# A change to a kernel

A Trainium2 kernel in raw Bass. Each change is traced through the code before it is run; then its result is given, and at the end why.

## The inputs

From the reference program:

~~~python
D_MODEL = 1024
BATCH = 1
SEQ = 512
DEPTH = 2
CHUNK = 64
HGRN_BLOCK = 16
SB_BLOCK = 128
N_EVEN = (DEPTH + 1) // 2
N_ODD = DEPTH // 2
A_HEADS = 4
A_DK = 128
A_DV = 128
A_QK = A_HEADS * A_DK
A_V = A_HEADS * A_DV
B_HEADS = 4
B_HD = 128
B_WIDTH = B_HEADS * B_HD
P_EVEN = 2 * A_QK + 2 * A_V + 3 * B_WIDTH
MIX_EVEN = A_V + B_WIDTH
C_HEADS = 8
C_DQK = 64
C_DV = 128
C_QK = C_HEADS * C_DQK
C_V = C_HEADS * C_DV
C_CONV = 4
P_ODD = 2 * C_QK + 2 * C_V + 2 * C_HEADS
FFN_DIM = 2816
FFN_CONV = 3
EPS = 1e-6
DEPTH_2 = 1
HEAD_DIM = 64
N_HEADS = D_MODEL // HEAD_DIM
N_HEADS_A = N_HEADS // 2
N_HEADS_B = N_HEADS - N_HEADS_A
DILATED_CONFIGS = ((128, 1), (512, 4), (2048, 16))
BLOCK = 128
KV_RANK = D_MODEL // 8
IDX_HEADS = 8
IDX_DIM = 64
IDX_SCALE = (IDX_HEADS * IDX_DIM) ** -0.5
TOPK_MAX = 256
D_FF = -(-8 * D_MODEL // (3 * 256)) * 256
D_IN = sum(SPLITS)
_drawn_inputs = setup_inputs
def setup_inputs(seed=0):
    out = dict(first_inputs(seed))
    for name, value in second_inputs(seed + 1).items():
        if name != "x":
            out[name + "_2"] = value
    return out
def setup_inputs(seed=0):
    import zlib
    import numpy as np
    out = dict(_drawn_inputs(seed))
    spreads = {}
    factors = {'norm_mix_g': 4.187,
     'norm_ffn_g': 4.337,
     'hgrn_norm_g': 7.382,
     'odd_conv_b': 7.48,
     'odd_norm_g': 8.0,
     'ffn_conv_b': 5.152,
     'b_ada_2': 3.361,
     'g_attn_2': 3.771,
     'kv_norm_g_2': 8.0,
     'g_ffn_2': 8.0,
     'g_final_2': 2.791}
    for name, (base, spread) in spreads.items():
        noise = np.random.default_rng([zlib.crc32(name.encode()), seed]).standard_normal(out[name].shape)
        drawn = base * np.exp(spread * noise) if base else spread * noise
        out[name] = jnp.asarray(drawn.astype(out[name].dtype))
    for name, factor in factors.items():
        out[name] = (out[name] * factor).astype(out[name].dtype)
    return out
~~~

## The kernel

This version passes the check below. Parts that the changes do not touch are left out, as marked.

~~~python
from contextlib import ExitStack
import numpy as np
import concourse.bass as bass
from concourse import mybir
F32 = mybir.dt.float32
F32R = mybir.dt.float32r
U8 = mybir.dt.uint8
ALU = mybir.AluOpType
ACT = mybir.ActivationFunctionType
ds = bass.ds
P = 128
D = 1024
T = 512
KT = D // P
NTB = T // P
FF = 2816
FT = FF // P
# ... lines 18 to 26 left out
COLS = [("ada_b", 144), ("norm_mix_g", 16), ("norm_ffn_g", 16), ("hgrn_g", 4),
        ("oconv_w", 32), ("oconv_b", 8), ("onorm_g", 8), ("fconv_w", 132), ("fconv_b", 44),
        ("final_g", 8), ("g_attn", 8), ("kv_g", 1), ("g_ffn", 8), ("g_final", 8), ("eps", 1), ("gate_b", 2)]
COL = {}
# ... lines 31 to 37 left out
          ("attn_in", 16, (5, 5, 3, 3)), ("attn_out", 8, (2, 2, 2, 2)), ("ffn2", 44, (11, 11, 11, 11)),
          ("down2", 24, (2, 2, 2, 2))]
N0, G0 = {}, {}
NCHUNK = 0
_g = (1, 1, 1, 1)
for _name, _n, _u in PHASES:
    N0[_name], G0[_name] = NCHUNK, _g
    NCHUNK += _n
    _g = tuple(a + b for a, b in zip(_g, _u))
ADA_EARLY = 16
ADA_SLOTS = 4
WARM = (1, 1, 2, 14)
DOWN = (8, 8, 6)
OFF_I = [0, 512, 1024, 896]
OFF_J = [896, 1024, 512, 0]
BANK_I = [(0, 0), (1, 0), (2, 0), (1, 384)]
BANK_J = [(1, 384), (2, 0), (1, 0), (0, 0)]
def slopes():
    s = 2.0 ** (-8.0 * (np.arange(N_HEADS, dtype=np.float32) + 1.0) / N_HEADS)
    return [float(v) for v in s[0::2]], [float(v) for v in s[1::2]]
SLOPE_A, SLOPE_B = slopes()
PAIR_J = [[(1, 384), (2, 0), (1, 0), (0, 0)], [(4, 384), (2, 256), (4, 0), (3, 0)]]
SCORE_ORDER = [(0, 3), (1, 3), (0, 1), (1, 2), (0, 2), (1, 1), (0, 0), (1, 0)]
PIECES = [((0, 0, 0),), ((0, 1, 0), (0, 3, 384)), ((1, 0, 0),), ((1, 1, 0), (1, 3, 384)), ((0, 2, 0), (1, 2, 256))]
IDX_SCALE = 512.0 ** -0.5
GW = 40
HALF = T // 2
PAIR = 40
# ... lines 66 to 71 stand in the diff
         ("neg", 128), ("zero", 128), ("dist", 512), ("logmult", 512), ("sel", 1024), ("selcol", 64)]
CST = {}
NCONST = 0
for _name, _n in CONST:
    CST[_name] = NCONST
    NCONST += _n
NMASK = 11
def constants():
    p = np.arange(128)[:, None]
    f = np.arange(128)[None, :]
    c = np.zeros((128, NCONST), np.float32)
    c[:, CST["ident"]:][:, :128] = (p == f)
    c[:, CST["ones"]:][:, :128] = 1.0
    c[:, CST["neg_incl"]:][:, :128] = -(p >= f).astype(np.float32)
    c[:, CST["neg_ones"]:][:, :128] = -1.0
    c[:, CST["after"]:][:, :128] = (f > p)
    c[:, CST["neg"]:][:, :128] = NEG
    u = np.arange(512)[None, :]
    dist = p + 384 - u
    c[:, CST["dist"]:][:, :512] = dist
    mult = (dist >= 0) * ((dist <= 128).astype(int) + (dist % 4 == 0) + (dist % 16 == 0))
    c[:, CST["logmult"]:][:, :512] = np.where(mult > 0, np.log(np.maximum(mult, 1)), NEG)
    for h in range(8):
        c[:, CST["selcol"] + 9 * h] = 1.0
        c[h, CST["sel"] + 128 * h:CST["sel"] + 128 * h + 128] = 1.0
        c[32 + h, CST["sel"] + 128 * h:CST["sel"] + 128 * h + 128] = 1.0
    m = np.zeros((128, NMASK, 128), np.float32)
    x = (p ^ f) * (f > p)
# ... lines 100 to 118 left out
def build(nc, x_in, wstream, adastream, c_in, cols_in, const_in, mask_in, gatew_in, wuk_in, wuv_in, out):
    with ExitStack() as ctx:
# ... lines 121 to 124 left out
        X = sb("x_res", [P, KT, T])
# ... lines 126 to 136 left out
        sqt = sb("sq_tile", [P, 2, T])
# ... lines 138 to 144 left out
        M = [ctx.enter_context(nc.psum_tensor(f"mix{i}", [P, T], F32)) for i in range(4)]
        normps = M[2]
        rstdps = M[3]
        def const(name, n=128, rows=P):
            return cst[0:rows, CST[name]:CST[name] + n]
        def col(name, i=0, n=1):
            return cols[:, ds(COL[name] + i, n)]
# ... lines 152 to 251 left out
        bc_half = sem("rstd_bcast_half")
# ... lines 253 to 258 left out
        rstd_bc = sem("rstd_bcast")
# ... lines 260 to 268 left out
        out_done = sem("out_done")
        S = {}
        def sig(name):
            if name not in S:
                S[name] = sem(name)
            return S[name]
# ... lines 275 to 280 left out
        def _(sp):
            for m in range(2):
                sp.dma_start(X[:, 2 * m:2 * m + 2, :], x_in[:, 2 * m:2 * m + 2, :]).then_inc(x_loaded[m], 16)
            def ada(a, slot):
                sp.wait_ge(ada_used, a - ADA_SLOTS + 1)
                sp.dma_start(ada_raw[:, slot, :], adastream[ds(a, 1)].rearrange("a p n -> p (a n)")).then_inc(ada_loaded[slot], 16)
            def weights(n, slot, wait):
                if wait:
                    sp.wait_ge(w_split, n - RAW + 1)
                sp.dma_start(raw[:, slot, :], wstream[ds(n, 1)].rearrange("a p n -> p (a n)")).then_inc(raw_loaded[slot], 16)
            early(sp, 0)
            for n in range(RAW):
                weights(n, n, False)
            early(sp, 1)
            early(sp, 2)
            for n in range(RAW, 2 * RAW):
                weights(n, n % RAW, True)
                early(sp, n + 1)
            for k in range(5, KT):
                early(sp, k)
            def ahead(begin, end, group):
                with sp.Fori(begin, end) as b:
                    for u in range(4):
                        weights(4 * b + 2 * RAW + u, u % RAW, True)
                        if group is not None:
                            ada(4 * b + 4 * (group - begin) + u, u % ADA_SLOTS)
            ahead(0, 2, 4)
            ahead(2, 3, None)
            ahead(3, 4, 6)
            ahead(4, 5, None)
            ahead(5, 7, 7)
            for u in range(2):
                weights(32 + u, u % RAW, True)
                ada(36 + 2 * u, (36 + 2 * u) % ADA_SLOTS)
                ada(37 + 2 * u, (37 + 2 * u) % ADA_SLOTS)
            for u in range(2, 8):
                weights(32 + u, u % RAW, True)
            ahead(9, 24, 10)
            ahead(24, 34, None)
            sp.wait_ge(h_ready, KT * 5)
            ahead(34, 45, 25)
            first = 4 * 45 + 2 * RAW
            with sp.Fori(0, (NCHUNK - first) // 4) as b:
                for u in range(4):
# ... lines 325 to 332 stand in the diff
        def _(pool):
            def split_at(n, it, u, wait):
                s = u % SPL
                pool.wait_ge(raw_loaded[u % RAW], 16 * (4 // RAW) * it + 16 * (u // RAW) + 16)
                if wait:
                    pool.wait_ge(pe_done, n - SPL + 1)
                    pool.tensor_tensor(pgate[:], pgate[:], pgate[:], ALU.mult)
                pool.tensor_scalar(whi[s][:], raw[:, u % RAW, :], 1.0, 0.0, ALU.mult, ALU.add).then_inc(w_hi_done, 1)
                pool.wait_ge(w_hi_done, n + 1)
                pool.tensor_tensor(wlo[s][:], raw[:, u % RAW, :], whi[s][:].bitcast(F32), ALU.subtract).then_inc(w_split, 1)
            pool.memset(pgate[:], 0.0).then_inc(sig("pool_gate"), 1)
            pool.wait_ge(sig("pool_gate"), 1)
            for u in range(4):
                split_at(u, 0, u, u >= SPL)
            with pool.Fori(1, NCHUNK // 4) as b:
                for u in range(4):
# ... lines 349 to 354 stand in the diff
                pe.matmul(out_ap, w_h, r_h, start=first, stop=False)
                pe.matmul(out_ap, w_h, r_l, start=False, stop=False)
                return pe.matmul(out_ap, w_l, r_h, start=False, stop=last)
            def tile_chunk(n, s, bank, uses):
                pe.wait_ge(w_split, n + 1)
                pe.wait_ge(gfree[bank], uses)
                for k in range(KT):
                    mm = three(G[bank][:], whi[s][:, k * P:(k + 1) * P], wlo[s][:, k * P:(k + 1) * P],
                               Hhi[:, k, :], Hlo[:, k, :], k == 0, k == KT - 1)
                mm.then_inc(pe_done, 1)
            def token_body(n, s0, uses, between=None):
                for u in range(4):
                    if u and between is not None:
                        between(u)
                    s = (s0 + u) % SPL
                    pe.wait_ge(w_split, n + u + 1)
                    for j in range(NTB):
                        if u == 0:
                            pe.wait_ge(gfree[j], uses[j])
                        for kk in range(2):
                            k = 2 * u + kk
                            a, b = Hhi[:, k, j * P:(j + 1) * P], Hlo[:, k, j * P:(j + 1) * P]
                            wh, wl = whi[s][:, kk * T:(kk + 1) * T], wlo[s][:, kk * T:(kk + 1) * T]
                            pe.matmul(G[j][:], a, wh, start=(k == 0), stop=False)
                            pe.matmul(G[j][:], a, wl, start=False, stop=False)
                            mm = pe.matmul(G[j][:], b, wh, start=False, stop=(k == KT - 1))
                    mm.then_inc(pe_done, 1)
            def first_tiles(phase, fill, count=2, before={}):
# ... lines 383 to 405 left out
            def tiles(phase, bodies, done=0, wide=2):
                if done == 0 and phase in FILL:
# ... lines 408 to 413 left out
                if bodies > first:
                    with pe.Fori(first, bodies) as i:
                        for u in range(4):
                            tile_chunk(4 * i + N0[phase] + 4 * done + u, (N0[phase] + u) % SPL, u, i + G0[phase][u] + done)
# ... lines 418 to 434 left out
            def keep_warm(n, bank=M[0]):
                for _ in range(n):
                    pe.matmul(bank[:, 0:256], const("ones"), cst[:, 0:256], start=True, stop=True)
            borders = [0]
            def partial_sums(c0, tile, first, last, blocks=range(NTB)):
                for j in blocks:
                    mm = pe.matmul(normps[:, c0 + j:c0 + j + 1], tile[:, j * P:(j + 1) * P], const("ones")[:, 0:1],
                                   start=first and j == 0, stop=last, skip_group_check=True)
                return mm
            def norm_scale(r):
                borders[0] += 1
                pe.wait_ge(sq_added, KT * r + KT - 1)
                partial_sums(0, sqacc, True, False)
                c0, last = 0, sqt[:, 1, :]
                if r == 4:
                    pe.wait_ge(gsq_added, KT)
                    c0, last = 8, work[:, 1, :]
                    partial_sums(c0, work[:, 2, :], False, False)
                keep_warm(WARM[0])
                pe.wait_ge(sq_half, borders[0])
                partial_sums(c0, last, False, True, (0, 1))
                if r == 4:
                    pe.wait_ge(gsq_ready, KT)
                else:
                    pe.wait_ge(sq_ready, KT * (r + 1))
                partial_sums(c0, last, False, True, (2, 3)).then_inc(norm_sum, 1)
                keep_warm(WARM[1])
            def token_rows(ps, c0, blocks=range(NTB)):
                for j in blocks:
                    mm = pe.matmul(ps[:, j * P:(j + 1) * P], rst[:, c0 + j:c0 + j + 1].broadcast_to([P, P]), const("ident"),
                                   start=True, stop=True)
                return mm
            def bcast(ps, count, c0=0):
                pe.wait_ge(rstd_ready, count)
                token_rows(ps, c0).then_inc(rstd_bc, 1)
            bc = [0]
            def norm(r):
                norm_scale(r)
                c0 = 8 if r == 4 else 0
                bc[0] += 1
                pe.wait_ge(rstd_ready, bc[0])
                token_rows(M[0], c0, (0, 1)).then_inc(bc_half, 1)
                token_rows(rstdps, c0, (2, 3, 0, 1)).then_inc(rstd_bc, 1)
                if r == 4:
                    pe.wait_ge(sq_ready, KT * (r + 1))
                    partial_sums(0, sqt[:, 1, :], False, True).then_inc(norm_sum, 1)
                elif r != 6:
                    keep_warm(WARM[2], M[1])
            pe.wait_ge(sig("ones_set"), 1)
            for _ in range(WARM[3]):
                pe.matmul(M[0][:, 0:256], sqacc[:, 0:P], sqacc[:, 0:256], start=True, stop=True)
            pe.wait_ge(sq_added, KT - 1)
            for j in range(NTB):
                mm = pe.matmul(normps[:, j:j + 1], XN[:, 0, j * P:(j + 1) * P], sqacc[:, 0:1], start=j == 0, stop=True, skip_group_check=True)
            mm.then_inc(norm_sum, 1)
            pe.wait_ge(const_in_sem, 16)
            bc[0] += 1
            bcast(rstdps, bc[0])
            keep_warm(4)
            def stick_z(h):
                if h == 0:
                    for u in (2, 3):
                        pe.wait_ge(gfree[u], G0["even_out"][u])
                    pe.wait_ge(sig("lvl_copied"), 26)
                if h == 1:
                    pe.wait_ge(sig("hgrn_y"), 4)
                if h == 3:
                    pe.wait_ge(sig("stick_evict"), 1)
                for u in range(2):
                    pe.wait_ge(gfree[u], G0["even_in"][u] + (6 + h if h < 2 else 9))
                def product(f, i):
                    return pe.matmul(stick_bank(f, i), PT[:, 4 + f, i * P:(i + 1) * P], PT[:, f, i * P:T],
                                     start=not (i == 3 or (f == 2 and i == 2)), stop=True, skip_group_check=True)
# ... lines 508 to 515 left out
            def stick_r(h, tiles_, done):
# ... lines 517 to 526 left out
                if done:
                    mm.then_inc(sig(done), 1)
# ... lines 529 to 580 left out
            def scan_squares(h):
# ... lines 582 to 584 left out
                for j in range(NTB):
                    mm = pe.matmul(M[1][:, 4 * h + j:4 * h + j + 1], sqt[:, h % 2, j * P:(j + 1) * P], const("ones")[:, 0:1], start=True, stop=True)
                mm.then_inc(sig("hgrn_ss"), 1)
            def scan_spread(h):
# ... lines 589 to 593 left out
                token_rows(M[h % 3], 4 * h).then_inc(sig("hgrn_bc"), 1)
# ... lines 595 to 697 left out
            def msquares(h):
                pe.matmul(M[0][0:8, :], head_row(h), sqt[:, h % 2, :], start=False, stop=True, tile_position=(0, 0),
# ... lines 700 to 777 left out
            def index_logits(h):
# ... lines 779 to 783 left out
                if h == 1:
                    pe.wait_ge(sig("wi_ready"), 1)
                    pe.wait_ge(sig("x_normed"), KT)
# ... lines 787 to 801 left out
            for j in range(NTB):
                mm = pe.matmul(normps[:, j:j + 1], sqt[:, 0, j * P:(j + 1) * P], const("ones")[:, 0:1], start=True, stop=True)
# ... lines 804 to 809 left out
            bcast(rstdps, bc[0])
# ... lines 811 to 898 left out
        def _(dve):
# ... lines 900 to 914 left out
            def residual(n, m, bank, gate):
                dve.wait_ge(pe_done, n + 1)
                dve.scalar_tensor_tensor(out=X[:, ds(m, 1), :].rearrange("p a t -> p (a t)"), in0=G[bank][:], scalar=modv[:, ds(gate + m, 1)],
                                         in1=X[:, ds(m, 1), :].rearrange("p a t -> p (a t)"), op0=ALU.mult, op1=ALU.add).then_inc(gfree[bank], 1)
            def last_residual(n, m, bank, gate):
                dve.wait_ge(pe_done, n + 1)
                for half, done in ((slice(0, HALF), last_half), (slice(HALF, T), gfree[bank])):
                    dve.scalar_tensor_tensor(out=X[:, m, half], in0=G[bank][:, half], scalar=modv[:, gate + m:gate + m + 1],
                                             in1=X[:, m, half], op0=ALU.mult, op1=ALU.add).then_inc(done, 1)
            def inverse_rms(n, src):
                dve.wait_ge(rms_ready, src)
                return dve.reciprocal(rst[:, 0:n], rms[:, 0:n])
            def ready(ins):
                ins.then_inc(rstd_ready, 1)
                inverses_done[0] += 1
            def spread():
                diags[0] += 1
                dve.wait_ge(rstd_bc, diags[0])
            rms_n = [0]
            borders = [0]
            def border_inverses(c0):
                borders[0] += 1
                rms_n[0] += 1
                dve.wait_ge(rms_ready, rms_n[0])
                ready(dve.reciprocal(rst[:, c0:c0 + 4], rms[:, c0:c0 + 4]))
                dve.wait_ge(bc_half, borders[0])
            def norm(r, fill, g, shift_scale, first_gain=None):
# ... lines 942 to 947 left out
                border_inverses(0 if first_gain is None else 8)
                def scaled(k, part=slice(0, T), done=t_ready, bank=rstdps):
                    dve.scalar_tensor_tensor(out=work[:, k % 4, part], in0=X[:, k, part], scalar=a[:, k:k + 1], in1=bank[:, part],
                                             op0=ALU.mult, op1=ALU.mult).then_inc(done, 1)
# ... lines 952 to 956 left out
                scaled(0, slice(0, HALF), t_half, M[0])
                spread()
                scaled(0, slice(HALF, T))
# ... lines 960 to 964 left out
                if first_gain is not None:
                    rms_n[0] += 1
                    ready(inverse_rms(4, rms_n[0]))
            for bank in range(4):
                dve.memset(rms[:, bank:bank + 1], 0.0).then_inc(gfree[bank], 1)
# ... lines 970 to 972 left out
            def first_modulation(k):
                dve.wait_ge(ada_first[k], 16)
                for u, m in ((0, k), (1, KT + k)):
                    product_sum(ada_early[:, 2 * k + u, :], C1, col("ada_b", m), modv[:, m:m + 1])
                dve.wait_ge(ada_used, 2 * k + 2)
                dve.scalar_tensor_tensor(out=acol[:, k:k + 1], in0=modv[:, KT + k:KT + k + 1], scalar=1.0,
                                         in1=col("norm_mix_g", k), op0=ALU.add, op1=ALU.mult).then_inc(sig("first_gain"), 1)
# ... lines 980 to 982 left out
            def first_scaled(k):
                dve.tensor_tensor(XN[:, k, :], X[:, k, :], rstdps[:], ALU.mult).then_inc(sig("first_scaled"), 1)
# ... lines 985 to 992 left out
            rms_n[0] += 1
            ready(inverse_rms(4, rms_n[0]))
# ... lines 995 to 1011 left out
            def stick_p(h):
# ... lines 1013 to 1015 left out
                for b, (part, bank) in enumerate(stick_parts(h)):
                    if h == 2 and b == 2:
                        dve.wait_ge(sig("stick_abs"), 1)
                    ins = dve.scalar_tensor_tensor(out=PP[h % 2][:, part], in0=bank, scalar=0.0, in1=E1[h % 3][:, part],
                                                   op0=ALU.max, op1=ALU.add)
                link(ins)
                for i in range(NTB):
                    o = slice(OFF_I[i], OFF_I[i] + P)
                    ins = dve.tensor_tensor(PP[h % 2][:, o], PP[h % 2][:, o], const("after"), ALU.mult)
# ... lines 1025 to 1085 left out
            for h in range(4):
                dve.wait_ge(sig("hgrn_bc"), h + 1)
                dve.scalar_tensor_tensor(out=PT[:, 8 + h, :], in0=PT[:, 8 + h, :], scalar=col("hgrn_g", h), in1=M[h % 3][:],
                                         op0=ALU.mult, op1=ALU.mult).then_inc(sig("hgrn_y"), 1)
            stick_mask(0)
            dve.wait_ge(sig("hgrn_y"), 4)
            for h in range(4):
                dve.tensor_tensor(PT[:, 8 + h, :], PT[:, 8 + h, :], PT[:, 16 + h, :], ALU.mult).then_inc(sig("mix_out"), 1)
            early_ada(7, 1)
            stick_p(1)
            early_ada(8, 0)
            def stick_low(k, src):
                dve.wait_ge(hhi_ready, KT * 1 + k + 1)
                dve.tensor_tensor(Hlo[:, k, :], src, Hhi[:, k, :].bitcast(F32), ALU.subtract).then_inc(h_ready, 1)
            stick_p(2)
            stick_p(3)
            stick_mask(1)
            stick_low(0, PT[:, 8, :])
            stick_low(1, PT[:, 9, :])
            stick_mask(2)
            stick_low(2, PT[:, 10, :])
            stick_low(3, PT[:, 11, :])
            stick_low(4, PT[:, 0, :])
            stick_low(5, SETS[1][0][:])
            stick_mask(3)
            stick_low(6, SETS[2][0][:])
            early_ada(8, 1)
            stick_low(7, SETS[3][0][:])
            early_ada(9, 0)
            early_ada(9, 1)
            def normed_x(r, g, bank=rstdps, done=False):
                if not done:
                    border_inverses(0)
                    dve.scalar_tensor_tensor(out=X[:, 0, 0:HALF], in0=X[:, 0, 0:HALF], scalar=g[:, 0:1], in1=M[0][:, 0:HALF],
                                             op0=ALU.mult, op1=ALU.mult)
                spread()
# ... lines 1122 to 1128 stand in the diff
                dve.wait_ge(mod_added, gate // 4 - 1)
                for m in range(KT - 1):
                    residual(N0[phase] + m, m, m % 4, gate)
                    add_square_prev(r, m)
                last_residual(N0[phase] + KT - 1, KT - 1, 3, gate)
            def add_square_prev(r, m):
                dve.wait_ge(sq_ready, KT * r + m + 1)
                dve.wait_ge(sq_added, KT * r + m)
                dve.tensor_tensor(sqacc[:], sqacc[:], sqt[:, m % 2, :], ALU.add).then_inc(sq_added, 1)
            def clear_squares():
                dve.memset(sqacc[:], 0.0).then_inc(sq_added, 1)
            clear_squares()
            residual_tiles("even_out", 1, 16)
            norm(1, 2, col("norm_ffn_g", 0, 8), (24, 32))
            def ffn(phase, f, conv, group=None, turn=0, c=None, groups=11):
                def bodies(begin, end, ada):
                    with dve.Fori(begin, end) as i:
                        for jj in range(2):
                            if ada:
                                ada_chunks(i + group, i + turn, (2 * jj, 2 * jj + 1), c)
                            y = work[:, jj, :]
                            if conv is not None:
                                dve.wait_ge(y_ready, 2 * i + FT * f + jj + 1)
                                dve.scalar_tensor_tensor(out=y[:, 1:T], in0=G[2 * jj][:, 0:T - 1], scalar=cols[:, ds(2 * i + conv + FT + jj, 1)],
                                                         in1=y[:, 1:T], op0=ALU.mult, op1=ALU.add).then_inc(sig("tap"), 1)
                                dve.wait_ge(sig("tap"), 2 * i + FT * f + jj + 1)
                                dve.scalar_tensor_tensor(out=y[:, 2:T], in0=G[2 * jj][:, 0:T - 2], scalar=cols[:, ds(2 * i + conv + jj, 1)],
                                                         in1=y[:, 2:T], op0=ALU.mult, op1=ALU.add).then_inc(gfree[2 * jj], 1)
# ... lines 1157 to 1189 left out
            norm(2, 3, col("norm_mix_g", 8, 8), (48, 56))
# ... lines 1191 to 1195 left out
            with dve.Fori(0, 2) as i:
                link.inside(i, 8)
                for u in range(4):
                    y = QK[:, ds(4 * i + u, 1), :].rearrange("p a t -> p (a t)")
                    dve.wait_ge(sig("oy"), 4 * i + u + 1)
                    for tap in range(3):
                        ins = dve.scalar_tensor_tensor(out=y[:, tap + 1:T], in0=G[u][:, 0:T - 1 - tap],
# ... lines 1203 to 1259 left out
            def gated(h):
                dve.wait_ge(sig("mnum"), h + 1)
                dve.wait_ge(sig("og_out"), h + 1)
                dve.scalar_tensor_tensor(out=NUM[:, h, :], in0=NUM[:, h, :], scalar=col("onorm_g", h), in1=OG[:, h, :],
# ... lines 1264 to 1323 left out
            norm(3, 5, col("norm_ffn_g", 8, 8), (72, 80))
            ffn("ffn1", 1, COL["fconv_w"] + 66, 25, 21, C2, 11)
            down("down1", 4, 88, gain=True)
            norm(7, 6, col("g_attn", 0, 8), (96, 104), first_gain=col("final_g", 0, 8))
            normed_x(4, col("final_g", 0, 8), bank=M[1], done=True)
# ... lines 1329 to 1332 left out
            for h in range(8):
# ... lines 1334 to 1336 left out
                for j in range(NTB):
# ... lines 1338 to 1340 left out
                    else:
                        ins = dve.scalar_tensor_tensor(out=SC[:, seg(j)], in0=Z[h % 2][:, seg(j)], scalar=w, in1=SC[:, seg(j)],
# ... lines 1343 to 1345 left out
            rms_n[0] += 1
            ready(inverse_rms(4, rms_n[0]))
# ... lines 1348 to 1364 left out
            link(dve.tensor_tensor(T2[:, 5, :], T2[:, 5, :], rstdps[:], ALU.mult))
            dve.tensor_scalar(T2[:, 5, :], T2[:, 5, :], col("kv_g"), None, ALU.mult).then_inc(sig("ckv_n"), 1)
# ... lines 1367 to 1371 left out
            def bias(g):
# ... lines 1373 to 1375 left out
                else:
                    for j in range(NTB):
                        ins = dve.scalar_tensor_tensor(out=BI[:, g % 4, seg(j)], in0=DL[:, 384 - P * j:T], scalar=-SLOPE_B[g - 8],
# ... lines 1379 to 1398 left out
            def normalised(p):
# ... lines 1400 to 1402 left out
                dve.tensor_tensor(sqt[:, p % 2, :], G[2][:], rows[:], ALU.mult).then_inc(sig("att_y"), 1)
            def pair_low(k):
                dve.wait_ge(hhi_ready, KT * 7 + k + 1)
                dve.tensor_tensor(Hlo[:, k, :], sqt[:, k % 2, :], Hhi[:, k, :].bitcast(F32), ALU.subtract).then_inc(h_ready, 1)
# ... lines 1407 to 1429 left out
            norm(6, 8, col("g_ffn", 0, 8), (120, 128))
            ffn("ffn2", 2, None)
            down("down2", 6, 136)
            normed_x(7, col("g_final", 0, 8))
        @block.scalar
        def _(act):
            link = Link(act, act_step)
            nrm = [0]
            scaled = [0]
            borders = [0]
            def roots(c0, bias):
                nrm[0] += 1
                act.wait_ge(norm_sum, nrm[0])
                act.activation(rms[:, c0:c0 + 4], normps[:, c0:c0 + 4], ACT.Sqrt, bias=bias, scale=1.0 / D).then_inc(rms_ready, 1)
            def norm(r, fill, shift, table=None):
                roots(0, col("eps"))
# ... lines 1446 to 1448 left out
            def high_tiles(shift):
                act.wait_ge(t_half, borders[0])
                act.activation(Hhi[:, 0, 0:HALF], work[:, 0, 0:HALF], ACT.Identity, bias=modv[:, shift:shift + 1])
                act.wait_ge(t_ready, scaled[0] + 1)
                act.activation(Hhi[:, 0, HALF:T], work[:, 0, HALF:T], ACT.Identity, bias=modv[:, shift:shift + 1]).then_inc(hhi_ready, 1)
# ... lines 1454 to 1458 left out
            for m in range(2, 4):
                act.dma_start(X[:, 2 * m:2 * m + 2, :], x_in[:, 2 * m:2 * m + 2, :]).then_inc(x_loaded[m], 16)
# ... lines 1461 to 1464 left out
            for m in range(KT):
                if m % 2 == 0:
                    act.wait_ge(x_loaded[m // 2], 16)
                act.activation(XN[:, m, :], X[:, m, :], ACT.Square).then_inc(sq_ready, 1)
# ... lines 1469 to 1472 left out
            nrm[0] += 1
            act.wait_ge(norm_sum, nrm[0])
            act.activation(rms[:, 0:4], normps[:, 0:4], ACT.Sqrt, bias=col("eps"), scale=1.0 / D).then_inc(rms_ready, 1)
            for k in range(KT):
# ... lines 1477 to 1480 left out
                link(act.activation(work[:, k % 4, :], XN[:, k, :], ACT.Identity, scale=acol[:, k:k + 1], bias=modv[:, k:k + 1]))
                act.activation(Hhi[:, k, :], work[:, k % 4, :], ACT.Copy).then_inc(hhi_ready, 1)
            act.wait_ge(c_loaded[1], 16)
            act.activation(cact[:, 1, :], cact[:, 1, :], ACT.Silu).then_inc(cact_ready, 1)
            def empty(c, tile, scale=1.0):
                act.wait_ge(pe_done, N0["even_in"] + c + 1)
                act.activation(PT[:, tile, :], G[c % 4][:], ACT.Copy, scale=scale).then_inc(gfree[c % 4], 1)
# ... lines 1488 to 1491 left out
            act.activation(KK[:], PT[:, 12:16, :], ACT.Sigmoid, scale=-1.0)
            act.activation(PT[:, 12:16, :], PT[:, 12:16, :], ACT.Sigmoid).then_inc(sig("gates_ready"), 1)
            act.wait_ge(sig("gates_ready"), 1)
            act.activation(rms[:, 30:31], cols[:, 0:1], ACT.Copy).then_inc(sig("lvl_qk"), 1)
            act.activation(KP, KK[:], ACT.Copy).then_inc(sig("kp_init"), 1)
            def tokens(i, c):
                act.wait_ge(pe_done, N0["even_in"] + c)
                for j in range(4):
                    act.activation(VT[:, i, j, :], G[j][:], ACT.Copy).then_inc(gfree[j], 1)
            def head_tile(c):
                act.wait_ge(pe_done, N0["even_in"] + 20 + c + 1)
                act.activation(PT[:, c // 2 + 4 * (c % 2), :], G[c % 2][:], ACT.Copy, scale=1.0 if c % 2 else float(P) ** -0.5).then_inc(gfree[c % 2], 1)
            def stick_soft(h):
# ... lines 1505 to 1507 left out
                for b in (2, 0, 1):
                    part, bank = stick_parts(h)[b]
                    ins = act.activation(E1[h % 3][:, part], bank, ACT.Abs)
# ... lines 1511 to 1513 left out
                link(act.activation(E1[h % 3], E1[h % 3], ACT.Exp, scale=-1.0))
                act.activation(E1[h % 3], E1[h % 3], ACT.Ln, bias=1.0).then_inc(sig("stick_l"), 1)
            def stick_weights(h):
                act.wait_ge(sig("stick_r"), h + 1)
                for b, (part, bank) in enumerate(stick_parts(h)):
                    if h >= 2 and b == 2:
                        act.wait_ge(sig("stick_rest"), 1)
                    ins = act.activation(E1[h % 3][:, part], bank, ACT.Exp)
                ins.then_inc(sig("stick_exp"), 1)
            def between_blocks(L):
# ... lines 1524 to 1526 left out
                for h in range(4):
                    act.wait_ge(sig("lvl_mm"), (18 if L == 8 else 22) + h + 1)
                    if L == 8:
                        act.activation(AO8[:, h, :], M[h][:, 0:256], ACT.Copy).then_inc(sig("lvl_copied"), 1)
                    else:
                        act.activation(AO9[:, h, :], M[h][:], ACT.Copy).then_inc(sig("lvl_copied"), 1)
            def scan_copy(h):
# ... lines 1534 to 1536 left out
                act.activation(sqt[:, h % 2, :], M[h % 3][:], ACT.Square).then_inc(sig("hgrn_sq"), 1)
                act.activation(PT[:, 8 + h, :], M[h % 3][:], ACT.Copy).then_inc(sig("hgrn_copied"), 1)
# ... lines 1539 to 1558 left out
            act.activation(rms[:, 0:16], M[1][:, 0:16], ACT.Sqrt, bias=col("eps"), scale=1.0 / P).then_inc(sig("hgrn_rms"), 1)
# ... lines 1560 to 1564 left out
            act.activation(PT[:, 0, :], SETS[0][0][:], ACT.Copy).then_inc(sig("stick_evict"), 1)
# ... lines 1566 to 1568 left out
            def stick_high(k, src):
                act.activation(Hhi[:, k, :], src, ACT.Copy).then_inc(hhi_ready, 1)
            stick_soft(2)
            stick_soft(3)
            stick_weights(1)
            act.wait_ge(sig("mix_out"), 4)
            stick_high(0, PT[:, 8, :])
            stick_high(1, PT[:, 9, :])
            stick_weights(2)
            stick_high(2, PT[:, 10, :])
            stick_high(3, PT[:, 11, :])
            act.wait_ge(sig("stick_evict"), 1)
            stick_high(4, PT[:, 0, :])
            act.wait_ge(sig("stick_o"), 2)
            stick_high(5, SETS[1][0][:])
            stick_weights(3)
            act.wait_ge(sig("stick_o"), 3)
            stick_high(6, SETS[2][0][:])
            act.wait_ge(sig("stick_o"), 4)
            stick_high(7, SETS[3][0][:])
            def squares(r, phase, gain=None):
                act.preload_act_table(ACT.Sqrt)
                if gain is not None:
                    link(act.activation(gain, col("final_g", 0, 8), ACT.Square))
                    link(act.activation(gain, gain, ACT.Sqrt, bias=col("eps")))
                for m in range(KT - 1):
                    act.wait_ge(gfree[m % 4], m // 4 + G0[phase][m % 4] + 1)
                    act.wait_ge(sq_added, KT * r + m - 1)
                    act.activation(sqt[:, m % 2, :], X[:, m, :], ACT.Square).then_inc(sq_ready, 1)
# ... lines 1598 to 1603 stand in the diff
                if gain is not None:
                    act.wait_ge(gsq_added, m + 1)
                for half, there, count, done in ((slice(0, HALF), last_half, borders[0], sq_half),
                                                 (slice(HALF, T), gfree[3], G0[phase][3] + 2, sq_ready if gain is None else gsq_ready)):
                    act.wait_ge(there, count)
                    if gain is None:
                        act.activation(sqt[:, 1, half], X[:, m, half], ACT.Square).then_inc(done, 1)
                    else:
                        act.activation(work[:, 1, half], X[:, m, half], ACT.Square, scale=gain[:, m:m + 1]).then_inc(done, 1)
            squares(1, "even_out")
            norm(1, 2, 24, ACT.Gelu_apprx_tanh)
            def ffn(phase, f, taps, bias):
                with act.Fori(0, 11) as i:
                    for jj in range(2):
                        y = work[:, jj, :]
                        j = 2 * i + jj
                        act.wait_ge(pe_done, 4 * i + N0[phase] + 2 * jj + 1)
                        act.wait_ge(gfree[2 * jj + 1], i + G0[phase][2 * jj + 1])
                        if taps is not None:
                            act.activation(y, G[2 * jj][:], ACT.Identity, bias=cols[:, ds(j + bias, 1)],
                                           scale=cols[:, ds(j + taps + 2 * FT, 1)]).then_inc(y_ready, 1)
                            act.wait_ge(gfree[2 * jj], i + G0[phase][2 * jj] + 1)
                            act.activation(y, y, ACT.Gelu_apprx_tanh).then_inc(z_ready, 1)
                        else:
                            act.activation(y, G[2 * jj][:], ACT.Silu).then_inc(z_ready, 1)
                            act.wait_ge(z_ready, j + FT * f + 1)
                            act.activation(rms[:, 30 + jj:31 + jj], y[:, 0:1], ACT.Copy).then_inc(gfree[2 * jj], 1)
                        act.wait_ge(gfree[2 * jj + 1], i + G0[phase][2 * jj + 1] + 1)
                        act.activation(Phi[:, ds(j, 1), :].rearrange("p a t -> p (a t)"), work[:, 2 + jj, :], ACT.Copy).then_inc(phi_ready, 1)
# ... lines 1633 to 1639 left out
            with act.Fori(0, 2) as i:
                for u in range(4):
# ... lines 1642 to 1644 left out
                    act.activation(y, G[u][:], ACT.Identity, bias=cols[:, ds(c + COL["oconv_b"], 1)],
                                   scale=cols[:, ds(c + COL["oconv_w"] + 24, 1)]).then_inc(sig("oy"), 1)
# ... lines 1647 to 1652 left out
            act.activation(GF[:], M[2][32:40, :], ACT.Copy).then_inc(sig("gate_copied"), 1)
# ... lines 1654 to 1656 left out
            link(act.activation(GE[:], GE[:], ACT.Exp, scale=-1.0))
            act.activation(GE[:], GE[:], ACT.Ln, bias=1.0).then_inc(sig("gate_soft"), 1)
            act.wait_ge(sig("gate_m"), 1)
            act.activation(GE[:], GE[:], ACT.Exp, scale=-1.0).then_inc(sig("gate_scans"), 1)
            with act.Fori(0, 2) as i:
                act.wait_ge(pe_done, 4 * i + N0["odd_in"] + 12)
                for j in range(4):
                    act.activation(OV[:, j, ds(512 * i, 512)], G[j][:], ACT.Copy).then_inc(gfree[j], 1)
# ... lines 1665 to 1667 left out
            def numerators(h):
# ... lines 1669 to 1671 left out
                act.activation(sqt[:, h % 2, :], G[3][:], ACT.Square).then_inc(sig("msq"), 1)
                act.activation(NUM[:, h, :], G[3][:], ACT.Copy).then_inc(sig("mnum"), 1)
# ... lines 1674 to 1676 left out
            def early_sums():
                act.wait_ge(sig("mss"), EARLY_HEADS)
                act.wait_ge(sig("mden"), EARLY_HEADS + 1)
                act.activation(GA[:], M[0][0:8, :], ACT.Copy)
# ... lines 1681 to 1685 left out
            def early_roots():
                act.wait_ge(sig("mvar"), 1)
                act.activation(GA[0:EARLY_HEADS, :], GB[0:EARLY_HEADS, :], ACT.Sqrt, scale=1.0 / P).then_inc(sig("mrms"), 1)
            def last_roots():
                act.wait_ge(sig("mvar"), 2)
                act.activation(rst[:], floor[:], ACT.Sqrt, scale=1.0 / P).then_inc(sig("mrms"), 1)
            def head_high(h):
                act.wait_ge(sig("mixo"), h + 1)
                act.activation(Hhi[:, h, :], NUM[:, h, :], ACT.Copy).then_inc(hhi_ready, 1)
            act.wait_ge(sig("floor_cols"), 1)
            act.activation(floor[:], M[2][:, 0:32], ACT.Copy).then_inc(sig("floor_copied"), 1)
# ... lines 1697 to 1727 left out
            act.activation(sqt[:, 1, :], X[:, KT - 1, :], ACT.Square).then_inc(sq_ready, 1)
            high_tiles(96)
            roots(0, col("eps"))
            for c in range(6):
                act.wait_ge(pe_done, N0["idx_in"] + c + 1)
                if c == 5:
                    link(act.activation(sqt[:, 0, :], G[1][:], ACT.Square))
                if c == 4:
                    act.activation(T2[0:64, 4, :], G[0][0:64, :], ACT.Copy)
                    act.activation(T2[64:128, 4, :], G[0][0:64, :], ACT.Copy)
                    act.activation(wirow, G[0][64:72, :], ACT.Copy, scale=IDX_SCALE).then_inc(gfree[0], 1)
                else:
                    act.activation(T2[:, c, :], G[c % 4][:], ACT.Copy).then_inc(gfree[c % 4], 1)
            act.activation(rms[:, 30:31], cols[:, 0:1], ACT.Copy).then_inc(sig("ckv_sq"), 1)
            act.wait_ge(sig("wi_t"), 1)
            act.activation(wi[:], M[3][:, 0:32], ACT.Copy).then_inc(sig("wi_ready"), 1)
# ... lines 1744 to 1751 left out
            nrm[0] += 1
            act.wait_ge(norm_sum, nrm[0])
            act.activation(rms[:, 0:4], normps[:, 0:4], ACT.Sqrt, bias=col("eps"), scale=1.0 / P).then_inc(rms_ready, 1)
            def evict(chunk, bank, tile, scale=1.0):
                act.wait_ge(pe_done, N0["attn_in"] + chunk + 1)
                act.activation(T2[:, tile, :], G[bank][:], ACT.Copy, scale=scale).then_inc(gfree[bank], 1)
# ... lines 1758 to 1761 left out
            for u in range(4):
                act.wait_ge(sig("kb_mm"), u + 1)
                act.activation(T2[:, u, :], M[u][:], ACT.Copy).then_inc(sig("kb_copied"), 1)
            for j in range(NTB):
                act.wait_ge(sig("vb_mm"), j + 1)
                act.activation(VB[:, j, :], M[j][:], ACT.Copy).then_inc(sig("vb_copied"), 1)
            act.wait_ge(pe_done, N0["attn_in"] + 12)
            for j in range(4):
                act.activation(VA[:, j, :], G[j][:], ACT.Copy).then_inc(gfree[j], 1)
# ... lines 1771 to 1777 left out
            def copy_turned(p, pieces):
# ... lines 1779 to 1781 left out
                for c in pieces:
                    act.wait_ge(sig("att_t"), 6 * p + c + 1)
                    if c < 4:
                        dst = PS[:, c // 2, 512 * (c % 2):512 * (c % 2) + 512]
                        ins = act.activation(dst, G[c % 2][:], ACT.Copy)
                    elif c == 4:
                        ins = act.activation(PS[:, :, 1024:TRI], G[0][:].rearrange("p (a t) -> p a t", a=2), ACT.Copy)
                    else:
                        act.wait_ge(sig("att_i0"), p + 1)
                        if p >= 1:
                            act.wait_ge(sig("att_y"), p)
                        ins = act.activation(rows[:], G[1][:], ACT.Copy)
                    ins.then_inc(sig("att_c"), 1)
            def pair_high(k):
                act.wait_ge(sig("att_y"), k + 1)
                act.activation(Hhi[:, k, :], sqt[:, k % 2, :], ACT.Copy).then_inc(hhi_ready, 1)
            exps(0)
            exps(1)
            for u in range(4):
                evict(12 + u, u % 2, 6 + u, 0.125)
            for p in range(8):
                if p + 1 < 8:
                    exps(2 * p + 2)
                copy_turned(p, (0, 1))
                if p + 1 < 8:
                    exps(2 * p + 3)
                copy_turned(p, (2, 3))
                if p >= 1:
                    pair_high(p - 1)
                copy_turned(p, (4, 5))
            pair_high(7)
            squares(5, "attn_out")
            norm(5, 8, 120, ACT.Silu)
# ... lines 1815 to 1820 stand in the diff
    return w.reshape(8, 128, m, 128).transpose(2, 1, 0, 3).reshape(m, 128, 1024)
def token_chunks(w):
    g = w.shape[1] // 512
    return w.reshape(4, 2, 128, g, 512).transpose(3, 0, 2, 1, 4).reshape(4 * g, 128, 1024)
def down_chunks(w):
    t = w.reshape(FT, 128, 8, 128).transpose(2, 1, 0, 3)
    out = np.zeros((8, 3, 128, 8, 128), w.dtype)
    out[:, 0], out[:, 1], out[:, 2, :, :6] = t[:, :, 0:8], t[:, :, 8:16], t[:, :, 16:22]
    return out.reshape(24, 128, 1024)
def pair_tiles(w):
    return w.reshape(D, 2, FT, 128).transpose(0, 2, 1, 3).reshape(D, 2 * FF)
def prepare(i):
    w = i["even_w_in"][0]
    qa, fa, ia, ga, qb, kb, vb = [w[:, 512 * n:512 * n + 512] for n in range(7)]
    o = i["odd_w_in"][0]
    b = i["w_in_2"][0]
    b_qa, b_ka, b_va, b_qb = [b[:, 512 * n:512 * n + 512] for n in range(4)]
    ckv, qi, ki, wi = b[:, 2048:2176], b[:, 2176:2688], b[:, 2688:2752], b[:, 2752:2760]
    heads = [a[:, 128 * h:128 * h + 128] for h in range(4) for a in (qb, kb)]
    chunks = [tile_chunks(np.concatenate([qa, fa], 1)), token_chunks(ia), tile_chunks(ga), token_chunks(vb), tile_chunks(np.concatenate(heads, 1)),
              tile_chunks(i["even_w_out"][0]), tile_chunks(pair_tiles(i["ffn_w_in"][0])), down_chunks(i["ffn_w_out"][0]),
              tile_chunks(o[:, 0:1024]), token_chunks(o[:, 1024:2048]), tile_chunks(o[:, 2048:3072]),
              tile_chunks(i["odd_w_out"][0]), tile_chunks(pair_tiles(i["ffn_w_in"][1])), down_chunks(i["ffn_w_out"][1]),
              tile_chunks(np.concatenate([qi, ki, wi, np.zeros((D, 56), b.dtype), ckv, b_qa, b_ka], 1)), token_chunks(b_va), tile_chunks(b_qb),
              tile_chunks(i["w_out_2"][0]), tile_chunks(pair_tiles(i["w_gu_2"][0])), down_chunks(i["w_down_2"][0])]
    wstream = np.concatenate(chunks, 0)
    assert wstream.shape[0] == NCHUNK
    def ada(a):
        return a.T.reshape(48, 128, 1024)
# ... lines 1850 to 1860 left out
    put("g_attn", i["g_attn_2"]); put("kv_g", i["kv_norm_g_2"]); put("g_ffn", i["g_ffn_2"]); put("g_final", i["g_final_2"])
# ... lines 1862 to 1887 left out
~~~

## The check

Each version is built for the chip and then run in the instruction-level simulator with its race detector on. The run must end, and the outputs must be finite and agree with the reference within bounds. A version can fail by a data race, a semaphore race, a deadlock, NaN or inf, wrong values, a read of memory that it has not written, or a refusal by the build. The simulator fills memory that was never written with NaN and refuses most reads of bytes that still belong to an earlier tile.

## Change 1, to the kernel above

~~~diff
--- before.py
+++ after.py
@@ -66,6 +66,8 @@
 EARLY_HEADS = 5
 EARLY_ROUNDS = 6
 WIDE_OUT = 3
+POOL_OUT = (4, 5, 6)
+DVE_OUT = (0, 1, 2, 3, 7)
 SPREAD_BANK = (2, 1, 2, 1, 2, 3, 1, 2)
 SPREAD_AFTER = {2: 1, 3: 2, 4: 3, 6: 4, 7: 5}
 CONST = [("ident", 128), ("ones", 128), ("neg_incl", 128), ("neg_ones", 128), ("after", 128),
@@ -325,8 +327,8 @@
                     weights(4 * b + first + u, u % RAW, True)
             for u in range((NCHUNK - first) % 4):
                 weights(first + (NCHUNK - first) // 4 * 4 + u, u % RAW, True)
-            for k in range(KT):
-                sp.wait_ge(sig("x_normed"), KT + k + 1)
+            for i, k in enumerate(DVE_OUT):
+                sp.wait_ge(sig("x_normed"), KT + i + 1)
                 sp.dma_start(out[:, k, :], X[:, k, :]).then_inc(out_done, 16)
             sp.wait_ge(out_done, 16 * KT)
         @block.gpsimd
@@ -349,6 +351,9 @@
                     split_at(4 * b + u, b, u, True)
             for u in range(NCHUNK % 4):
                 split_at(NCHUNK // 4 * 4 + u, NCHUNK // 4, u, True)
+            pool.wait_ge(sig("rstd_copied"), 1)
+            for k in POOL_OUT:
+                pool.tensor_tensor(X[:, k, :], X[:, k, :], sqt[:, 0, :], ALU.mult).then_inc(sig("pool_out"), 1)
         @block.tensor
         def _(pe):
             def three(out_ap, w_h, w_l, r_h, r_l, first, last):
@@ -1122,7 +1127,7 @@
                 if not done:
                     dve.scalar_tensor_tensor(out=X[:, 0, HALF:T], in0=X[:, 0, HALF:T], scalar=g[:, 0:1], in1=bank[:, HALF:T],
                                              op0=ALU.mult, op1=ALU.mult).then_inc(sig("x_normed"), 1)
-                for k in range(0 if done else 1, KT):
+                for k in (range(KT) if done else DVE_OUT[1:]):
                     dve.scalar_tensor_tensor(out=X[:, k, :], in0=X[:, k, :], scalar=g[:, k:k + 1], in1=bank[:],
                                              op0=ALU.mult, op1=ALU.mult).then_inc(sig("x_normed"), 1)
             def residual_tiles(phase, r, gate):
@@ -1598,6 +1603,9 @@
                     if gain is not None:
                         act.wait_ge(gsq_added, m + 1)
                         act.activation(work[:, m % 2, :], X[:, m, :], ACT.Square, scale=gain[:, m:m + 1]).then_inc(gsq_ready, 1)
+                if r == 6:
+                    for k in POOL_OUT:
+                        act.activation(X[:, k, :], X[:, k, :], ACT.Copy, scale=col("g_final", k))
                 m = KT - 1
                 borders[0] += 1
                 act.wait_ge(sq_added, KT * r + m - 1)
@@ -1815,6 +1823,11 @@
             ffn("ffn2", 2, None, None)
             squares(6, "down2")
             roots(0, col("eps"))
+            act.wait_ge(rstd_bc, nrm[0])
+            act.activation(sqt[:, 0, :], rstdps[:], ACT.Copy).then_inc(sig("rstd_copied"), 1)
+            for i, k in enumerate(POOL_OUT):
+                act.wait_ge(sig("pool_out"), i + 1)
+                act.dma_start(out[:, k, :], X[:, k, :]).then_inc(out_done, 16)
     return nc
 def tile_chunks(w):
     m = w.shape[1] // 128
~~~

### Trace

1. The hunks, in order.
- Constants: `POOL_OUT = (4, 5, 6)`, `DVE_OUT = (0, 1, 2, 3, 7)`.
- SP: stores only the tiles of `DVE_OUT`, waiting on `x_normed` at `KT + i + 1`; `out_done` still awaited at 128.
- Pool: waits on new `rstd_copied`, multiplies `X[:, 4..6, :]` by `sqt[:, 0, :]`, increments new `pool_out`.
- DVE `normed_x`: with `done=False` the loop covers 1, 2, 3, 7; it reads `bank`, by default `rstdps` = `M[3]`.
- ACT `squares`, `r == 6`: three in-place Copy activations on `X[:, 4..6, :]` with `scale=col("g_final", k)`, no increment, no wait.
- ACT tail: waits on `rstd_bc`, copies `rstdps[:]` into `sqt[:, 0, :]`, then stores tiles 4 to 6 after `pool_out`.

2. `x_normed` and `out_done`. The printed calls are `normed_x(4, ..., done=True)` and `normed_x(7, ...)`. The first keeps `range(KT)` and gives 8 increments. The second gives one for the second half of tile 0 (9), then tiles 1, 2, 3, 7 (10, 11, 12, 13). SP waits for 9 to 13 for k = 0, 1, 2, 3, 7: each count names the tile stored. All increments come from DVE. `out_done` gets 5 × 16 from SP and 3 × 16 from ACT, 128 in all, and the one wait is for the full 128, so sharing the semaphore is harmless.

3. Can `act.wait_ge(rstd_bc, nrm[0])` be met, and by the right broadcast? On PE every `norm_sum` increment must pair with one `rstd_bc` increment. First norm: one and one. `norm(r)`: `norm_scale` gives one `norm_sum`, `token_rows(rstdps, ...)` one `rstd_bc`. For `r == 4` a second `norm_sum` follows; its broadcast goes to `M[1]`, and `normed_x(4, ..., bank=M[1], done=True)` calls `spread()`, which waits on `rstd_bc`, so it counts there too. The kv norm has `nrm[0] += 1` on ACT and `bcast(rstdps, bc[0])` on PE. Tally: first, borders 1, 2, 3, two at border 4, kv, borders 5, 6 make 9 on each side. The last `roots` leaves `nrm[0]` at 9 and the last broadcast makes `rstd_bc` 9. Some of those call sites are left out; the printed ones agree. No cycle: the broadcast needs `rstd_ready`, which needs `rms_ready` from `roots`, issued earlier on ACT.

4. Legality and values. Pool's operands are `X` and `sqt`, both SBUF, [128, 512]; no PSUM operand. A DMA from ACT is already of the kind at `act.dma_start(X[...], x_in[...])`, a plain HWDGE copy. The per-partition `scale` on a Copy is within what the Trainium skill's "ScalarE: Activation LUTs" gives for ACTIVATE, `func(scale * in + bias)` with pointer operands; whether the builder limits it for Copy is not in the printed lines. Arithmetic: tiles 4 to 6 are squared unscaled in the loop `m in range(7)`, then scaled by `g_final`, then by rstd. The product equals `X * g * rstd`. Tile 7 is squared after and is untouched. No new memory is allocated.

5. The in-place scale against earlier users of `X[:, 4..6, :]`. DVE's `residual` writes are covered by `act.wait_ge(gfree[m % 4], ...)` in trips 4, 5, 6. The ACT Squares read the same bytes that the Copy overwrites, on the same engine. Trip 5 waits `sq_added >= 52`, trip 6 waits `>= 53`. By `add_square_prev`, trip m of DVE waits `sq_ready >= 48 + m + 1` and raises `sq_added` to `48 + m + 1`. So 53 means Square 4 has completed, which closes k = 4. Square 6 has no such wait before the Copies: the next wait, `sq_added >= 54`, comes after them. Square 6 reads tile 6, two Copies follow, and the third overwrites tile 6. Only ScalarE's FIFO queue stands between read and write. This is a same-engine write after read; the Trainium skill does not say that such a pair needs a semaphore, nor that it is safe. It stays open as a possible early report.

6. Do the scaled tiles reach Pool in order? The Copies carry no increment. `rstd_copied` fires at completion of a later ACT instruction, five instructions on, issued after waits on `norm_sum` and `rstd_bc` that themselves depend on later ACT work (`sq_half`, `sq_ready`, `rms_ready`). The printed code leans on later increments elsewhere (`T2[0:64, 4, :]` before `gfree[0]`), but strictly this edge rests on in-order completion on ScalarE. Plausible, ranked low.

7. The write of `sqt[:, 0, :]`. Last writer: Square of trip 6 (`m % 2 = 0`). Last reader: `add_square_prev(6, 6)`, raising `sq_added` to 55. PE's `norm_scale(6)` waits `sq_added >= KT * r + KT - 1` = 55 before the sums that give `norm_sum`, and `roots` waits on `norm_sum`. The chain closes the overwrite. PE's last partial sums read `sqt[:, 1, :]`, the other half. Pool reads `sqt[:, 0, :]` after `rstd_copied`, and ACT's stores wait `pool_out` 1, 2, 3, one per tile. The three Pool instructions write disjoint tiles.

8. The read of `rstdps`. `rstdps = M[3]`, a [128, 512] fp32 tensor, 2 KiB per partition, one whole bank, all four quadrants. PE writes it in `token_rows(rstdps, c0, (2, 3, 0, 1)).then_inc(rstd_bc, 1)`. Two engines now wait for that same increment. DVE: `spread()` waits `rstd_bc >= diags[0]` (9), then reads `bank[:, HALF:T]` for tile 0 and `bank[:]` for tiles 1, 2, 3, 7, five instructions back to back. ACT: `act.wait_ge(rstd_bc, nrm[0])` (9), then `act.activation(sqt[:, 0, :], rstdps[:], ACT.Copy)`. Is there an edge between the two? DVE does not wait on `rstd_copied`; only Pool does. ACT does not wait on `x_normed`; only SP does in this stretch. ACT has nothing else queued after `roots`, and DVE has only the half tile that reads `M[0]`, so both are released by one increment and start together. The Trainium skill's "PSUM — Partial Sum Buffer" states that any two of TensorE, ScalarE and VectorE on one bank and quadrant at once collide, ScalarE read against VectorE read included, with an error raised and wrong data for the readers. Before the change only DVE read `M[3]` here. The change creates an unordered ScalarE and VectorE pair on one bank.

9. Weighing. Counts on `x_normed`, `out_done`, `pool_out` and `rstd_bc` agree, so no hang is expected, and the arithmetic is unchanged. The unordered ACT and DVE reads of `M[3]` (step 8) have no edge on any schedule and rank first. The same-engine write after read on tile 6 (step 5) comes earlier in time but is only possible; it would fall in the same class. A refusal of the pointer scale on Copy is a small residual chance. The forecast is a race report on the `rstdps` bank at the final norm.

Verdict before the run: it fails with a data race (chance of passing: 20 in 100).

### Result

The version failed with a data race.

~~~text
PsumBankConflict: PSUM bank conflict (core 0): Activation READ(mix3) and the earlier DVE READ(mix3) both use PSUM bank 7, partitions 0-31, and nothing orders them: the earlier instruction is DVE instruction #1488 and engine Activation is only synchronized with DVE instructions through #1482.
Prior Instruction I-8250 : DVE TensorScalarPtr out=[dt.float32@x_res_set+3584:[[4096, 128], [1, 512]]] in=[dt.float32@x_res_set+3584:[[4096, 128], [1, 512]], dt.float32@cols_set+436:[[440, 128], [1, 1]], dt.float32@mix3_set:[[512, 128], [1, 512]]] op0=AluOpType.mult reverse0=False op1=AluOpType.mult reverse1=False apply_transpose=False is_tensor_scalar_addr=False is_scalar_tensor_tensor=True is_tensor_tensor_scan=False negate_second_output=False  update:S[x_normed]++1
Current Instruction I-9583 : ACT Activation wait:S[rstd_bcast]>=9 out=[dt.float32@sq_tile_set:[[1024, 128], [1, 512]]] in=[dt.float32@mix3_set:[[512, 128], [1, 512]], 0, 1, 0] func=ActivationFunctionType.Copy  update:S[rstd_copied]++1
~~~

## Trying a fix

Step 8 found this fault: the message's bank 7 is `M[3]`, DVE #1488 is the tile 7 product, and ACT, released by `rstd_bcast` at 9, follows DVE only through #1482. A DVE wait on `rstd_copied` supplies the edge; ACT waiting for `x_normed` would delay Pool further.

~~~diff
--- before.py
+++ after.py
@@ -1126,4 +1126,5 @@
                 spread()
                 if not done:
+                    dve.wait_ge(sig("rstd_copied"), 1)
                     dve.scalar_tensor_tensor(out=X[:, 0, HALF:T], in0=X[:, 0, HALF:T], scalar=g[:, 0:1], in1=bank[:, HALF:T],
                                              op0=ALU.mult, op1=ALU.mult).then_inc(sig("x_normed"), 1)
~~~

All five DVE reads of `M[3]` now follow the completion of the ACT copy. No cycle arises: the copy needs broadcast 9, whose DVE reciprocal is issued before the new wait. `rstd_copied` rises once and both waiters ask for 1. The `done=True` call skips the wait. What remains is the unmarked Copies of step 6 reaching Pool, and `X` tiles 4 to 6 at the stores; both look ordered, so a pass is likely. Chance of passing: 86 in 100.

The patched version passed the check.

The pass confirms that the wait orders the two readers of `M[3]` and closes no cycle; the patched version was not run on a chip. The patch cures the fault. The overlap of the ACT copy with the five DVE products, which it removes, was the fault itself; Pool and DVE may still share the work. An ACT wait for `x_normed` at `KT + 5` before the copy would also order the pair (not run).

## Why change 1 failed

The rule comes from the Trainium skill's "PSUM — Partial Sum Buffer" and agrees with the message: two engines must not touch one bank and quadrant at once, reads against reads included. DVE's reads of `bank[:]` stood in the passing kernel too, safe because no ACT instruction read `M[3]` after that broadcast. By that page a chip would raise a collision error and readers would mostly get wrong data when the reads overlap (not run).

The trace in hindsight. The forecast was right, and step 8 decided it. The message confirms step 3's count of 9 for the ACT wait, which rested partly on left-out call sites. Step 6 holds one false count: "five instructions on" from the Copies; with `gain` None only two Squares and the Sqrt of `roots` lie between, so the `rstd_copied` instruction is the fourth after the last Copy. The doubts of steps 4, 5 and 6 (pointer scale on Copy, same-engine overwrite of tile 6, no increment on the Copies) concern lines the patched version keeps, so the check accepts them; on a chip they are not run.

To carry over. When a change lets one of TensorE, ScalarE and VectorE access a PSUM bank and quadrant that another of them also uses, look for a wait, or a chain of waits, that orders the two accesses, reads against reads included: two accesses that both wait on the same increment are not ordered against each other by it.
